# First sorting pass rebuilt per quad: ranks from matmul prefix counts with a biased Relu, 16-bit keys, and a re-interleaved schedule of counting, moving, feature splitting and gathering

A Trainium2 kernel in Tile, reviewed for correctness before it was run.

## The reference

~~~python
import numpy as np
def setup_inputs():
    num_nodes, num_edges, dim = 4096, 65536, 128
    src = np.random.randint(0, num_nodes, size=num_edges)
    dst = np.random.randint(0, num_nodes, size=num_edges)
    return {
        "node_features": np.random.randn(num_nodes, dim).astype(np.float32),
        "edge_index_src": src.astype(np.int32),
        "edge_index_dst": dst.astype(np.int32),
    }
def reference(node_features: np.ndarray, edge_index_src: np.ndarray,
              edge_index_dst: np.ndarray) -> np.ndarray:
    num_nodes, dim = node_features.shape
    output = np.zeros((num_nodes, dim), dtype=np.float32)
    for i in range(len(edge_index_src)):
        output[edge_index_dst[i]] += node_features[edge_index_src[i]]
    return output
import numpy as _np_drawn
_drawn = setup_inputs
def setup_inputs():
    _np_drawn.random.seed(219964988)
    return _drawn()
~~~

## The kernel before

This version passed the check below.

~~~python
from contextlib import ExitStack
import concourse.bass as bass
import concourse.tile as tile
from concourse import bass_utils, mybir
from concourse._compat import with_exitstack
from concourse.masks import make_identity, make_lower_triangular
P = 128
F32 = mybir.dt.float32
BF16 = mybir.dt.bfloat16
I32 = mybir.dt.int32
U16 = mybir.dt.uint16
OP = mybir.AluOpType
AX = mybir.AxisListType
NB = 32
NCH = 24
NJ = 22
NH = NCH // 2
NQ = NCH // 4
QH = NQ // 2
CODE0 = 0x2000
ROW0 = P + (CODE0 >> 7)
KG = 8
GROUPS = (4, 8, 8, 4)
GE = 2
GB = 6
@with_exitstack
def kernel_body(
    ctx: ExitStack,
    tc: tile.TileContext,
    node_features: bass.AP,
    edge_index_src: bass.AP,
    edge_index_dst: bass.AP,
    out: bass.AP,
):
    nc = tc.nc
    N, D = node_features.shape
    E = edge_index_src.shape[0]
    T = E // P
    src32 = edge_index_src.tensor.reshape([E]).bitcast(I32)
    dst32 = edge_index_dst.tensor.reshape([E]).bitcast(I32)
    cst = ctx.enter_context(tc.tile_pool(name="cst", bufs=1))
    flagp = ctx.enter_context(tc.tile_pool(name="flagp", bufs=1))
    dram = ctx.enter_context(tc.tile_pool(name="dram", bufs=1, space=bass.MemoryType.DRAM))
    fmax = flagp.tile([P, 8], F32, name="fmax")
    flag_i = flagp.tile([1, 1], I32, name="flag_i")
    x3d = dram.tile([ROW0 + N, 3 * P], BF16, name="x3d")
    ident = cst.tile([P, P], F32, name="ident")
    make_identity(nc, ident[:])
    with ExitStack() as fast:
        fast.enter_context(tc.manual_schedule())
        _fast(fast, tc, node_features, src32, dst32, out, ident, fmax, flag_i, x3d, T)
    over = nc.values_load(flag_i[0:1, 0:1], min_val=0, max_val=1)
    with tc.If(over > 0):
        _general(tc, node_features, edge_index_src, edge_index_dst, out, ident)
def _fast(ctx, tc, X, src32, dst32, out, ident, fmax, flag_i, x3d, T):
    nc = tc.nc
    V, S, G, PE = nc.vector, nc.scalar, nc.gpsimd, nc.tensor
    COPY = mybir.ActivationFunctionType.Copy
    sb1 = ctx.enter_context(tc.tile_pool(name="sb1", bufs=1))
    sb2 = ctx.enter_context(tc.tile_pool(name="sb2", bufs=2))
    xg = ctx.enter_context(tc.tile_pool(name="xg", bufs=GB))
    ps = ctx.enter_context(tc.tile_pool(name="ps", bufs=2, space=bass.MemoryType.PSUM))
    NT = NCH * NJ
    raw = sb1.tile([P, 7 * NT], I32, name="raw", tag="c1")
    rawd = raw[:, :2 * NT].rearrange("p (t w) -> p t w", w=2)
    raws = raw[:, 2 * NT:4 * NT].rearrange("p (t w) -> p t w", w=2)
    blk_i = raw[:, 4 * NT:5 * NT]
    code_i = raw[:, 5 * NT:6 * NT]
    sblk_i = raw[:, 6 * NT:]
    nc.sync.dma_start(out=rawd[:, :T, :], in_=bass.AP(dst32, 0, [[2 * T, P], [2, T], [1, 2]]))
    nc.scalar.dma_start(out=raws[:, :T, :], in_=bass.AP(src32, 0, [[2 * T, P], [2, T], [1, 2]]))
    V.memset(rawd[:, T:, :], 4096)
    V.memset(raws[:, T:, :], 0)
    NX = 4
    BX = NB // NX
    xf = []
    for i in range(NX):
        xf.append(xg.tile([P, BX, P], F32, name="xf", tag="xg"))
        nc.sync.dma_start(out=xf[i][:], in_=X[i * BX * P:(i + 1) * BX * P, :].rearrange(
            "(s p) f -> p s f", p=P))
    identb = sb1.tile([P, P], BF16, name="identb")
    before = sb1.tile([P, P], BF16, name="before")
    ones = sb1.tile([P, P], BF16, name="ones")
    upto = sb1.tile([P, P], BF16, name="upto")
    iota = sb1.tile([P, P], U16, name="iota")
    iotas = sb1.tile([P, P], U16, name="iotas")
    zrow = sb1.tile([P, 3 * P], BF16, name="zrow")
    V.tensor_copy(out=identb[:], in_=ident[:])
    G.memset(ones[:], 1.0)
    G.affine_select(out=before[:], in_=ones[:], pattern=[[1, P]], base=0,
                    channel_multiplier=-1, compare_op=OP.is_gt, fill=0.0)
    G.affine_select(out=upto[:], in_=ones[:], pattern=[[-1, P]], base=0,
                    channel_multiplier=1, compare_op=OP.is_ge, fill=0.0)
    G.iota(iota[:], pattern=[[1, P]], base=0, channel_multiplier=0)
    G.iota(iotas[:], pattern=[[1, P]], base=CODE0 >> 7, channel_multiplier=0)
    psi = ps.tile([P, 2, P // 2], I32, name="psi", tag="psi", bufs=1)
    V.tensor_copy(out=psi[:, 0], in_=iota[:].bitcast(I32))
    V.tensor_copy(out=psi[:, 1], in_=iotas[:].bitcast(I32))
    piota, piotas = psi[:, 0].bitcast(U16), psi[:, 1].bitcast(U16)
    G.memset(zrow[:], 0.0)
    nc.sync.dma_start(out=x3d[:P, :], in_=zrow[:])
    nc.sync.dma_start(out=x3d[P:ROW0, :], in_=zrow[:ROW0 - P, :])
    p2b = [sb1.tile([P, NCH, P], BF16, name=f"p2b{i}") for i in range(2)]
    for t in p2b:
        G.memset(t[:, :NH, 64:], 0.0)
        G.memset(t[:, NH:, :64], 0.0)
    d_lo = rawd[:, :, 0]
    s_lo = raws[:, :, 0]
    kdh = [sb1.tile([P, NJ, NH], BF16, name=f"kd{h}") for h in range(2)]
    kb = sb1.tile([P, NQ, NJ, 4], BF16, name="kb")
    ka = sb1.tile([P, NQ, NJ, 4], U16, name="ka")
    V.tensor_single_scalar(out=blk_i, in_=d_lo, scalar=7, op=OP.logical_shift_right)
    for h in range(2):
        V.tensor_copy(out=kdh[h][:], in_=blk_i.rearrange("p (j c) -> p j c", c=NCH)[
            :, :, h * NH:(h + 1) * NH])
    oh1 = [sb1.tile([P, NJ, QH, NB, 4], BF16, name=f"oh1{h}", tag=f"o{h}") for h in range(2)]
    def oh1s(h):
        for b in range(NB):
            V.tensor_single_scalar(
                out=oh1[h][:].rearrange("p j q b l -> p (j q) b l")[:, :, b, :],
                in_=kdh[h][:].rearrange("p j (q l) -> p (j q) l", l=4),
                scalar=float(b), op=OP.is_equal)
    oh1s(0)
    V.tensor_scalar(out=code_i, in0=s_lo, scalar1=127, scalar2=7,
                    op0=OP.bitwise_and, op1=OP.logical_shift_left)
    V.scalar_tensor_tensor(out=code_i, in0=d_lo, scalar=127, in1=code_i,
                           op0=OP.bitwise_and, op1=OP.bitwise_or)
    V.tensor_single_scalar(out=sblk_i, in_=s_lo, scalar=7, op=OP.logical_shift_right)
    oh1s(1)
    def by_quad(t):
        return t.rearrange("p (j q l) -> p q j l", q=NQ, l=4)
    x3 = sb1.tile([P, NB, 3, P], BF16, name="x3")
    def x_part(i, v):
        part = x3[:, i * BX:(i + 1) * BX, v, :]
        S.activation(out=part, in_=xf[i][:], func=COPY, scale=-1.0)
        if v < 2:
            G.dma_start(out=xf[i][:], in_=part, accum_op=OP.add)
        else:
            at = ROW0 + i * BX * P
            nc.sync.dma_start(
                out=x3d[at:at + BX * P, :].rearrange("(s p) w -> p s w", p=P),
                in_=x3[:, i * BX:(i + 1) * BX, :, :].rearrange("p s v f -> p s (v f)"))
    for i in range(NX):
        x_part(i, 0)
    S.activation(out=kb[:], in_=by_quad(sblk_i), func=COPY, bias=1.0)
    S.activation(out=ka[:], in_=by_quad(code_i), func=COPY, bias=float(CODE0))
    kab = ka[:].bitcast(BF16)
    cum1 = [sb1.tile([P, NJ, QH, NB, 4], BF16, name=f"cum1{h}", tag=f"c{h}") for h in range(2)]
    def flat(t):
        return t[:].rearrange("p j q b l -> p j (q b l)")
    psb1 = ps.tile([P, 512], F32, name="psb1", tag="psA", bufs=3)
    for j in range(NJ):
        PE.matmul(out=psb1[:, :384], lhsT=before[:], rhs=flat(oh1[0])[:, j],
                  start=j == 0, stop=j == NJ - 1)
    S.copy(out=flat(cum1[0])[:, 0], in_=psb1[:, :384])
    def counts():
        c, o = flat(cum1[1]), flat(oh1[1])
        for j in range(NJ):
            psc = ps.tile([P, 512], F32, name="psc", tag="psA", bufs=3)
            todo = [(before, o[:, j])]
            if j >= 1:
                todo.append((ones, o[:, j - 1]))
            if j >= 2:
                todo += [(upto, o[:, j - 2]), (identb, c[:, j - 2])]
            for i, (w, rhs) in enumerate(todo):
                PE.matmul(out=psc[:, :384], lhsT=w[:], rhs=rhs, start=i == 0,
                          stop=i == len(todo) - 1)
            S.copy(out=c[:, j], in_=psc[:, :384])
            yield
    counting = counts()
    v1 = {}
    def spread1(q):
        v1[q] = sb2.tile([P, NJ, 2, NB, 4], BF16, name="v1", tag="t1")
        for k, key in ((0, kab), (1, kb[:])):
            V.tensor_tensor(out=v1[q][:, :, k], in0=oh1[q // QH][:, :, q % QH],
                            in1=key[:, q, :, None, :].to_broadcast([P, NJ, NB, 4]), op=OP.mult)
            yield
    rank1 = [sb1.tile([P, QH, 4, NJ, 2], BF16, name=f"rank1{h}") for h in range(2)]
    HJ = NJ // 2
    def ranks(h):
        for i in range(2):
            js = slice(i * HJ, (i + 1) * HJ)
            V.tensor_tensor(out=cum1[h][:, js], in0=cum1[h][:, js], in1=oh1[h][:, js], op=OP.mult)
            psr = ps.tile([P, 512], F32, name="psr", tag="psA", bufs=3)
            for b in range(NB):
                PE.matmul(out=psr[:, :HJ * NH], lhsT=identb[:],
                          rhs=cum1[h][:, js, :, b, :].rearrange("p j q l -> p (j q) l"),
                          start=b == 0, stop=b == NB - 1)
            for k in range(2):
                S.copy(out=rank1[h][:, :, :, js, k],
                       in_=psr[:, :HJ * NH].rearrange("p (j q l) -> p q l j", q=QH, l=4))
    def place(q):
        at = (q % 2 * QH + q // 2) * 4
        return slice(at, at + 4)
    sa = sb1.tile([P, NCH, NB], BF16, name="sa")
    sbk = sb1.tile([P, NCH, NB], BF16, name="sbk")
    def onehot(dst, keys2, n, m=P, io=None):
        io = (piota if io is None else io)[:, None, :m].to_broadcast([P, n, m])
        V.tensor_tensor(
            out=dst.rearrange("p i (m k) -> p i m k", k=2),
            in0=io.rearrange("p i (m k) -> p i m k", k=2),
            in1=keys2[:, :, None, :].to_broadcast([P, n, m // 2, 2]), op=OP.is_equal)
    def move1(q, meanwhile=lambda: None):
        psm = ps.tile([P, 512], F32, name="psm", tag="misc", bufs=1)
        for l in range(4):
            if l % 2 == 0:
                p1 = sb2.tile([P, 2, NJ, P], BF16, name="p1", tag="t2")
            onehot(p1[:, l % 2], rank1[q // QH][:, q % QH, l], NJ)
            js = [j for j in range(NJ) if j * NCH + q * 4 + l < T]
            for j in js:
                PE.matmul(out=psm[:, l * 64:(l + 1) * 64], lhsT=p1[:, l % 2, j, :],
                          rhs=v1[q][:, j, :, :, l].rearrange("p k b -> p (k b)"),
                          start=j == js[0], stop=j == js[-1])
            if l == 1:
                meanwhile()
        pv = psm[:, :256].rearrange("p (l k b) -> p l k b", l=4, k=2)
        S.copy(out=sa[:, place(q), :], in_=pv[:, :, 0, :])
        S.copy(out=sbk[:, place(q), :], in_=pv[:, :, 1, :])
    gidx = sb1.tile([P, NCH, KG], I32, name="gidx")
    gkey = sb1.tile([P, NCH, KG, 2], U16, name="gkey")
    gslo = sb1.tile([P, NCH, KG], U16, name="gslo")
    def gather_keys(q):
        cs = place(q)
        code = sa[:, cs, :KG].bitcast(U16)
        V.tensor_single_scalar(out=gslo[:, cs, :], in_=code, scalar=7, op=OP.logical_shift_right)
        V.tensor_single_scalar(out=gkey[:, cs, :, :], scalar=127, op=OP.bitwise_and,
                               in_=code[:, :, :, None].to_broadcast([P, 4, KG, 2]))
        V.scalar_tensor_tensor(out=gidx[:, cs, :], in0=sbk[:, cs, :KG], scalar=float(P),
                               in1=gslo[:, cs, :], op0=OP.mult, op1=OP.add)
    rows, psg, done = {}, {}, []
    def gather(d, q):
        t = xg.tile([P, 4, 3 * P], BF16, name="rows", tag="xg")
        for l in range(4):
            G.indirect_dma_start(
                out=t[:, l, :], out_offset=None, in_=x3d[:, :],
                in_offset=bass.IndirectOffsetOnAxis(ap=gidx[:, place(q).start + l, d:d + 1],
                                                    axis=0))
        rows[d, q] = t
    def gather_sum(d, q):
        oh = sb2.tile([P, 4, P], BF16, name="ohg", bufs=6)
        onehot(oh[:], gkey[:, place(q), d, :], 4)
        if q == 0:
            psg[d] = ps.tile([P, 512], F32, name="psg", tag="pso" if d == 1 else "psg",
                             bufs=2 if d == 1 else 1)
        t = rows.pop((d, q))
        for l in range(4):
            PE.matmul(out=psg[d][:, :3 * P], lhsT=oh[:, l, :], rhs=t[:, l, :],
                      start=q == 0 and l == 0, stop=q == NQ - 1 and l == 3)
        if q == NQ - 1:
            done.append((d, psg.pop(d)))
    def finish():
        for d, pso in done:
            res = sb2.tile([P, P], F32, name="res")
            V.tensor_reduce(out=res[:], in_=pso[:, :3 * P].rearrange("p (v f) -> p f v", v=3),
                            op=OP.add, axis=AX.X, negate=True)
            nc.sync.dma_start(out=out[d * P:(d + 1) * P, :], in_=res[:])
        done.clear()
    order = [(d, q) for q in range(NQ) for d in range(GE)]
    order += [(d, q) for d in range(GE, KG) for q in range(NQ)]
    issued, summed, ready = 0, 0, 0
    def issue(n):
        nonlocal issued
        while issued < min(n, ready):
            gather(*order[issued])
            issued += 1
    def add_up(n):
        nonlocal summed
        while summed < min(n, ready):
            issue(summed + GB)
            gather_sum(*order[summed])
            summed += 1
    def serve(q):
        nonlocal ready
        gather_keys(q)
        ready = GE * (q + 1)
        issue(summed + GB)
    def spread(q):
        for _ in spread1(q):
            pass
    spread(0)
    c, o = flat(cum1[0]), flat(oh1[0])
    fill = spread1(1)
    for j in range(1, NJ):
        V.tensor_tensor(out=c[:, j], in0=c[:, j - 1], in1=o[:, j - 1], op=OP.add)
        if j % 8 == 4:
            next(fill, None)
    for j in range(NJ):
        next(counting)
        if j % 4 == 3 and j // 4 < NX:
            x_part(j // 4, 1)
    ranks(0)
    for i in range(NX):
        x_part(i, 2)
    move1(0)
    move1(1, lambda: serve(0))
    spread(2)
    move1(2, lambda: serve(1))
    spread(3)
    ranks(1)
    serve(2)
    spread(4)
    move1(3)
    add_up(1)
    move1(4, lambda: serve(3))
    spread(5)
    add_up(3)
    move1(5, lambda: serve(4))
    for h in range(2):
        V.tensor_reduce(out=fmax[:, h:h + 1],
                        in_=rank1[h][:, :, :, :, 0].rearrange("p q l j -> p (q l) j"),
                        op=OP.max, axis=AX.XY)
    first = [KG + sum(GROUPS[:g]) for g in range(len(GROUPS))]
    keys2 = {}
    def pass2(g):
        d0, gd = first[g], GROUPS[g]
        g4 = gd // 4
        shape = [P, NCH, g4, NB, 4]
        if g == 0:
            both = sb1.tile([P, 2] + shape[1:], BF16, name="vc2", tag="o1")
            v2, cum2 = both[:, 0], both[:, 1]
            oh2 = sb1.tile(shape, BF16, name="oh2", tag="o0")[:]
        else:
            oh2 = sb1.tile(shape, BF16, name="oh2", tag="c0")[:]
            v2 = sb1.tile(shape, BF16, name="v2", tag="c1")[:]
            cum2 = sb1.tile(shape, BF16, name="cum2", tag="o0")[:]
        ds = slice(d0, d0 + gd)
        W = NB * gd
        def flat2(t):
            return t.rearrange("p c i s k -> p c (i s k)")
        for s in range(NB):
            V.tensor_single_scalar(
                out=oh2[:, :, :, s, :], in_=sbk[:, :, ds].rearrange("p c (i k) -> p c i k", k=4),
                scalar=float(s + 1), op=OP.is_equal)
        yield
        psb = ps.tile([P, 512], F32, name="psb", tag="misc", bufs=1)
        for h in range(2):
            for c in range(NH):
                PE.matmul(out=psb[:, h * W:(h + 1) * W], lhsT=before[:],
                          rhs=flat2(oh2)[:, h * NH + c], start=c == 0, stop=c == NH - 1)
        for h in range(2):
            S.copy(out=flat2(cum2)[:, h * NH], in_=psb[:, h * W:(h + 1) * W])
        yield
        for i in range(g4):
            V.tensor_tensor(out=v2[:, :, i], in0=oh2[:, :, i], op=OP.mult,
                            in1=sa[:, :, None, d0 + 4 * i:d0 + 4 * i + 4].to_broadcast(
                                [P, NCH, NB, 4]))
        cums = flat2(cum2).rearrange("p (h c) w -> p h c w", h=2)
        ohs2 = flat2(oh2).rearrange("p (h c) w -> p h c w", h=2)
        for c in range(1, NH):
            V.tensor_tensor(out=cums[:, :, c], in0=cums[:, :, c - 1], in1=ohs2[:, :, c - 1],
                            op=OP.add)
        yield
        yield
        V.tensor_tensor(out=flat2(cum2), in0=flat2(cum2), in1=flat2(oh2), op=OP.mult)
        yield
        psr = ps.tile([P, 512], F32, name="psr2", tag="misc", bufs=1)
        for s in range(NB):
            PE.matmul(out=psr[:, :NCH * gd], lhsT=identb[:],
                      rhs=cum2[:, :, :, s, :].rearrange("p c i k -> p (c i) k"),
                      start=s == 0, stop=s == NB - 1)
        rank2 = sb2.tile([P, gd, NCH, 2], BF16, name="rank2")
        for k in range(2):
            S.copy(out=rank2[:, :, :, k],
                   in_=psr[:, :NCH * gd].rearrange("p (c d) -> p d c", d=gd))
        yield
        pa = sb2.tile([P, gd, NB], BF16, name="pa")
        slo2 = sb2.tile([P, gd, NB, 2], U16, name="slo2")
        dlo2 = sb2.tile([P, gd, NB, 2], U16, name="dlo2")
        keys2[g] = (slo2, dlo2)
        per = 2 if g == 0 else gd
        ps2 = None
        for i in range(0, gd, 2):
            for d in range(i, i + 2):
                for h in range(2):
                    cs = slice(h * NH, (h + 1) * NH)
                    onehot(p2b[d % 2][:, cs, h * 64:h * 64 + 64], rank2[:, d, cs], NH, 64)
            yield
            if i % per == 0:
                ps2 = ps.tile([P, 512], F32, name="ps2", tag="misc", bufs=1)
            for d in range(i, i + 2):
                for c in range(NCH):
                    PE.matmul(out=ps2[:, d % per * NB:(d % per + 1) * NB],
                              lhsT=p2b[d % 2][:, c, :], rhs=v2[:, c, d // 4, :, d % 4],
                              start=c == 0, stop=c == NCH - 1)
            if (i + 2) % per == 0:
                ds = slice(i + 2 - per, i + 2)
                S.copy(out=pa[:, ds], in_=ps2[:, :per * NB].rearrange("p (d s) -> p d s", d=per))
            yield
            if (i + 2) % per == 0:
                pau = pa[:, ds].bitcast(U16).rearrange("p d s -> p (d s)")[:, :, None].to_broadcast(
                    [P, per * NB, 2])
                V.tensor_single_scalar(out=slo2[:, ds].rearrange("p d s k -> p (d s) k"), in_=pau,
                                       scalar=7, op=OP.logical_shift_right)
                V.tensor_single_scalar(out=dlo2[:, ds].rearrange("p d s k -> p (d s) k"), in_=pau,
                                       scalar=127, op=OP.bitwise_and)
        V.tensor_reduce(out=fmax[:, 2 + g:3 + g], in_=rank2[:, :, :, 0], op=OP.max, axis=AX.XY)
    def onehots(g, i):
        oh = sb2.tile([P, 2, NB, P], BF16, name="oh", tag="t2")
        for k, io in ((0, piotas), (1, piota)):
            onehot(oh[:, k], keys2[g][k][:, i], NB, io=io)
        return oh[:, 0], oh[:, 1]
    def blocks(k, oh, a):
        psa = ps.tile([P, 512], F32, name="psa", tag="psA", bufs=3)
        for i in range(4):
            s = k * 4 + i
            PE.matmul(out=psa[:, i * P:(i + 1) * P], lhsT=oh[0][:, s, :], rhs=oh[1][:, s, :],
                      start=True, stop=True)
        S.copy(out=a[:, k * 4:k * 4 + 4, :], in_=psa[:].rearrange("p (s m) -> p s m", s=4))
    def product(k, a, pso):
        for s in range(k * 4, k * 4 + 4):
            PE.matmul(out=pso[:, :3 * P], lhsT=a[:, s, :],
                      rhs=x3[:, s, :, :].rearrange("p v f -> p (v f)"),
                      start=s == 0, stop=s == NB - 1)
    def on(g, n=1):
        for _ in range(n):
            next(gens.get(g, iter(())), None)
    gens = {g: pass2(g) for g in range(len(GROUPS))}
    on(0)
    on(0)
    on(1)
    serve(5)
    on(1)
    on(0, 3)
    on(0)
    on(1)
    add_up(7)
    on(0)
    on(0)
    on(1, 2)
    on(0)
    ready = len(order)
    add_up(9)
    prev = None
    n0 = summed
    slot, slots = 0, sum(GROUPS)
    for g, gd in enumerate(GROUPS):
        for i in range(gd):
            oh = onehots(g, i)
            finish()
            if (g, i) == (0, 0):
                on(0)
                on(0)
            on(g + 1)
            a = sb2.tile([P, NB, P], BF16, name="a", tag="t1")
            pso = ps.tile([P, 512], F32, name="pso", tag="pso")
            for k in range(8):
                blocks(k, oh, a)
                if prev is not None:
                    product(k, prev[1], prev[2])
            if prev is not None:
                done.append((prev[0], prev[2]))
            on(g + 1)
            if g == 0 and i in (1, 2):
                on(g + 1, 2)
            slot += 1
            add_up(n0 + (len(order) - n0) * slot // slots)
            prev = (first[g] + i, a, pso)
        on(g + 1, 99)
    finish()
    for k in range(8):
        product(k, prev[1], prev[2])
    done.append((prev[0], prev[2]))
    finish()
    V.tensor_single_scalar(out=fmax[:, :2], in_=fmax[:, :2], scalar=-64.0, op=OP.add)
    fall = sb1.tile([P, 1], F32, name="fall")
    V.tensor_reduce(out=fall[:], in_=fmax[:, :2 + len(GROUPS)], op=OP.max, axis=AX.X)
    psf = ps.tile([P, 512], F32, name="psf", tag="misc", bufs=1)
    PE.transpose(out=psf[:1, :P], in_=fall[:], identity=ident[:])
    fone = sb1.tile([1, 1], F32, name="fone")
    V.tensor_reduce(out=fone[:], in_=psf[:1, :P], op=OP.max, axis=AX.X)
    V.tensor_single_scalar(out=flag_i[:], in_=fone[:], scalar=63.5, op=OP.is_gt)
def _general(tc, X, edge_src, edge_dst, out, ident):
    nc = tc.nc
    N, D = X.shape
    E = edge_src.shape[0]
    with ExitStack() as ctx:
        sb = ctx.enter_context(tc.tile_pool(name="gsb", bufs=1))
        ps = ctx.enter_context(tc.tile_pool(name="gps", bufs=1, space=bass.MemoryType.PSUM))
        strictL = sb.tile([P, P], F32, name="strictL")
        make_lower_triangular(nc, strictL[:], val=1.0, diag=False)
        zt = sb.tile([P, D], F32, name="zt")
        nc.vector.memset(zt[:], 0.0)
        for i in range(N // P):
            nc.gpsimd.dma_start(out=out[i * P:(i + 1) * P, :], in_=zt[:])
        idx = []
        for name, e in (("src", edge_src), ("dst", edge_dst)):
            h = e.tensor.reshape([E]).bitcast(I32)
            idx.append(bass.AP(h, 0, [[2 * P, E // P], [2, P], [1, 1]]))
        with tc.For_i(0, E // P, 1) as j:
            src_col = sb.tile([P, 1], I32, name="src_col")
            dst_col = sb.tile([P, 1], I32, name="dst_col")
            nc.gpsimd.dma_start(out=src_col[:], in_=idx[0][bass.ds(j, 1)].rearrange("o p w -> (o p) w"))
            nc.gpsimd.dma_start(out=dst_col[:], in_=idx[1][bass.ds(j, 1)].rearrange("o p w -> (o p) w"))
            rows = sb.tile([P, D], F32, name="rows")
            nc.gpsimd.indirect_dma_start(
                out=rows[:], out_offset=None, in_=X[:, :],
                in_offset=bass.IndirectOffsetOnAxis(ap=src_col[:, :1], axis=0))
            dst_f = sb.tile([P, 1], F32, name="dst_f")
            nc.vector.tensor_copy(out=dst_f[:], in_=dst_col[:])
            dst_t = ps.tile([P, P], F32, name="dst_t")
            nc.tensor.transpose(out=dst_t[:], in_=dst_f[:].to_broadcast([P, P]), identity=ident[:])
            dst_row = sb.tile([P, P], F32, name="dst_row")
            nc.vector.tensor_copy(out=dst_row[:], in_=dst_t[:])
            same = sb.tile([P, P], F32, name="same")
            nc.vector.tensor_tensor(out=same[:], in0=dst_f[:].to_broadcast([P, P]),
                                    in1=dst_row[:], op=OP.is_equal)
            earlier = sb.tile([P, P], F32, name="earlier")
            nc.vector.tensor_tensor(out=earlier[:], in0=same[:], in1=strictL[:], op=OP.mult)
            cnt = sb.tile([P, 1], F32, name="cnt")
            nc.vector.tensor_reduce(out=cnt[:], in_=earlier[:], op=OP.add, axis=AX.X)
            first = sb.tile([P, 1], F32, name="first")
            nc.vector.tensor_single_scalar(out=first[:], in_=cnt[:], scalar=0.0, op=OP.is_equal)
            sums = ps.tile([P, D], F32, name="sums")
            nc.tensor.matmul(out=sums[:], lhsT=same[:], rhs=rows[:], start=True, stop=True)
            m = sb.tile([P, D], F32, name="m")
            nc.vector.tensor_copy(out=m[:], in_=sums[:])
            use_f = sb.tile([P, 1], F32, name="use_f")
            nc.vector.tensor_scalar(out=use_f[:], in0=dst_f[:], scalar1=float(-N), scalar2=None,
                                    op0=OP.add)
            nc.vector.tensor_scalar(out=use_f[:], in0=use_f[:], scalar1=first[:, :1],
                                    scalar2=float(N), op0=OP.mult, op1=OP.add)
            use = sb.tile([P, 1], I32, name="use")
            nc.vector.tensor_copy(out=use[:], in_=use_f[:])
            nc.gpsimd.indirect_dma_start(
                out=out[:, :], out_offset=bass.IndirectOffsetOnAxis(ap=use[:, :1], axis=0),
                in_=m[:], in_offset=None, compute_op=OP.add, bounds_check=N - 1,
                oob_is_err=False)
_INS = ['node_features', 'edge_index_src', 'edge_index_dst']
_OUTS = [((4096, 128), 'float32')]
def kernel(**inputs):
    import numpy as _np
    import concourse.bacc as _bacc
    import concourse.tile as _tile
    from concourse import mybir as _mybir
    from concourse.bass_utils import run_bass_kernel_spmd as _run
    nc = _bacc.Bacc("TRN2", target_bir_lowering=False, num_devices=1)
    arrays, args = {}, []
    for name in _INS:
        a = _np.ascontiguousarray(inputs[name])
        if a.dtype.kind in "iu":
            a = a.astype(_np.int64)
        arrays[f"in_{name}_dram"] = a
        args.append(nc.dram_tensor(f"in_{name}_dram", a.shape, _mybir.dt.from_np(a.dtype), kind="ExternalInput").ap())
    for i, (shape, dtype) in enumerate(_OUTS):
        dt = _mybir.dt.from_np(_np.dtype(dtype))
        args.append(nc.dram_tensor(f"out_{i}_dram", shape, dt, kind="ExternalOutput").ap())
    with _tile.TileContext(nc) as tc:
        kernel_body(tc, *args)
    r = _run(nc, [arrays], core_ids=[0])
    got = tuple(r.results[0][f"out_{i}_dram"] for i in range(len(_OUTS)))
    return got[0]
~~~

## The change

The change replaces the two-half counting pass with six independent quads. For each quad, one-hots are built with a single `onehot`, per-step totals are summed on the TensorEngine and scanned on the VectorEngine. Ranks then come from a prefix matmul whose diagonal adds 4096, so one Relu with bias -4096 both masks and evacuates them. Keys stay 16-bit, and counting, the bf16 splitting of the features and the gathers are interleaved with `move1` so that the engines overlap.

~~~diff
--- before.py
+++ after.py
@@ -18,8 +18,9 @@
 NQ = NCH // 4
 QH = NQ // 2
 CODE0 = 0x2000
 ROW0 = P + (CODE0 >> 7)
+BIG = 4096.0
 KG = 8
 GROUPS = (4, 8, 8, 4)
 GE = 2
 GB = 6
@@ -40,9 +41,9 @@
     dst32 = edge_index_dst.tensor.reshape([E]).bitcast(I32)
     cst = ctx.enter_context(tc.tile_pool(name="cst", bufs=1))
     flagp = ctx.enter_context(tc.tile_pool(name="flagp", bufs=1))
     dram = ctx.enter_context(tc.tile_pool(name="dram", bufs=1, space=bass.MemoryType.DRAM))
-    fmax = flagp.tile([P, 8], F32, name="fmax")
+    fmax = flagp.tile([P, 16], F32, name="fmax")
     flag_i = flagp.tile([1, 1], I32, name="flag_i")
     x3d = dram.tile([ROW0 + N, 3 * P], BF16, name="x3d")
     ident = cst.tile([P, P], F32, name="ident")
     make_identity(nc, ident[:])
@@ -55,19 +56,19 @@
 def _fast(ctx, tc, X, src32, dst32, out, ident, fmax, flag_i, x3d, T):
     nc = tc.nc
     V, S, G, PE = nc.vector, nc.scalar, nc.gpsimd, nc.tensor
     COPY = mybir.ActivationFunctionType.Copy
+    RELU = mybir.ActivationFunctionType.Relu
     sb1 = ctx.enter_context(tc.tile_pool(name="sb1", bufs=1))
     sb2 = ctx.enter_context(tc.tile_pool(name="sb2", bufs=2))
     xg = ctx.enter_context(tc.tile_pool(name="xg", bufs=GB))
     ps = ctx.enter_context(tc.tile_pool(name="ps", bufs=2, space=bass.MemoryType.PSUM))
     NT = NCH * NJ
-    raw = sb1.tile([P, 7 * NT], I32, name="raw", tag="c1")
+    raw = sb1.tile([P, 5 * NT], I32, name="raw", tag="c1")
     rawd = raw[:, :2 * NT].rearrange("p (t w) -> p t w", w=2)
     raws = raw[:, 2 * NT:4 * NT].rearrange("p (t w) -> p t w", w=2)
-    blk_i = raw[:, 4 * NT:5 * NT]
-    code_i = raw[:, 5 * NT:6 * NT]
-    sblk_i = raw[:, 6 * NT:]
+    code_i = raw[:, 4 * NT:].bitcast(U16)[:, :NT]
+    sblk_i = raw[:, 4 * NT:].bitcast(U16)[:, NT:]
     nc.sync.dma_start(out=rawd[:, :T, :], in_=bass.AP(dst32, 0, [[2 * T, P], [2, T], [1, 2]]))
     nc.scalar.dma_start(out=raws[:, :T, :], in_=bass.AP(src32, 0, [[2 * T, P], [2, T], [1, 2]]))
     V.memset(rawd[:, T:, :], 4096)
     V.memset(raws[:, T:, :], 0)
@@ -80,18 +81,20 @@
             "(s p) f -> p s f", p=P))
     identb = sb1.tile([P, P], BF16, name="identb")
     before = sb1.tile([P, P], BF16, name="before")
     ones = sb1.tile([P, P], BF16, name="ones")
-    upto = sb1.tile([P, P], BF16, name="upto")
+    early = sb1.tile([P, P], BF16, name="early")
+    minus = sb1.tile([P, 1], F32, name="minus")
     iota = sb1.tile([P, P], U16, name="iota")
     iotas = sb1.tile([P, P], U16, name="iotas")
     zrow = sb1.tile([P, 3 * P], BF16, name="zrow")
     V.tensor_copy(out=identb[:], in_=ident[:])
     G.memset(ones[:], 1.0)
     G.affine_select(out=before[:], in_=ones[:], pattern=[[1, P]], base=0,
                     channel_multiplier=-1, compare_op=OP.is_gt, fill=0.0)
-    G.affine_select(out=upto[:], in_=ones[:], pattern=[[-1, P]], base=0,
-                    channel_multiplier=1, compare_op=OP.is_ge, fill=0.0)
+    G.affine_select(out=early[:], in_=before[:], pattern=[[1, P]], base=0,
+                    channel_multiplier=-1, compare_op=OP.not_equal, fill=BIG)
+    G.memset(minus[:], -BIG)
     G.iota(iota[:], pattern=[[1, P]], base=0, channel_multiplier=0)
     G.iota(iotas[:], pattern=[[1, P]], base=CODE0 >> 7, channel_multiplier=0)
     psi = ps.tile([P, 2, P // 2], I32, name="psi", tag="psi", bufs=1)
     V.tensor_copy(out=psi[:, 0], in_=iota[:].bitcast(I32))
@@ -103,33 +106,32 @@
     p2b = [sb1.tile([P, NCH, P], BF16, name=f"p2b{i}") for i in range(2)]
     for t in p2b:
         G.memset(t[:, :NH, 64:], 0.0)
         G.memset(t[:, NH:, :64], 0.0)
-    d_lo = rawd[:, :, 0]
-    s_lo = raws[:, :, 0]
-    kdh = [sb1.tile([P, NJ, NH], BF16, name=f"kd{h}") for h in range(2)]
-    kb = sb1.tile([P, NQ, NJ, 4], BF16, name="kb")
-    ka = sb1.tile([P, NQ, NJ, 4], U16, name="ka")
-    V.tensor_single_scalar(out=blk_i, in_=d_lo, scalar=7, op=OP.logical_shift_right)
-    for h in range(2):
-        V.tensor_copy(out=kdh[h][:], in_=blk_i.rearrange("p (j c) -> p j c", c=NCH)[
-            :, :, h * NH:(h + 1) * NH])
-    oh1 = [sb1.tile([P, NJ, QH, NB, 4], BF16, name=f"oh1{h}", tag=f"o{h}") for h in range(2)]
-    def oh1s(h):
-        for b in range(NB):
-            V.tensor_single_scalar(
-                out=oh1[h][:].rearrange("p j q b l -> p (j q) b l")[:, :, b, :],
-                in_=kdh[h][:].rearrange("p j (q l) -> p (j q) l", l=4),
-                scalar=float(b), op=OP.is_equal)
-    oh1s(0)
-    V.tensor_scalar(out=code_i, in0=s_lo, scalar1=127, scalar2=7,
-                    op0=OP.bitwise_and, op1=OP.logical_shift_left)
-    V.scalar_tensor_tensor(out=code_i, in0=d_lo, scalar=127, in1=code_i,
-                           op0=OP.bitwise_and, op1=OP.bitwise_or)
-    V.tensor_single_scalar(out=sblk_i, in_=s_lo, scalar=7, op=OP.logical_shift_right)
-    oh1s(1)
+    NL = NJ * 4
+    d_lo = raw[:, :2 * NT].bitcast(U16).rearrange("p (t w) -> p t w", w=4)[:, :, 0]
+    s_lo = raw[:, 2 * NT:4 * NT].bitcast(U16).rearrange("p (t w) -> p t w", w=4)[:, :, 0]
+    kd = [sb1.tile([P, NL, 2], U16, name=f"kd{q}") for q in range(NQ)]
+    kb = sb1.tile([P, NQ, NL, 2], BF16, name="kb")
+    ka = sb1.tile([P, NQ, NL, 2], U16, name="ka")
+    kab = ka[:].bitcast(BF16)
     def by_quad(t):
         return t.rearrange("p (j q l) -> p q j l", q=NQ, l=4)
+    def dst_keys(q):
+        V.tensor_single_scalar(
+            out=kd[q][:].rearrange("p (j l) k -> p j l k", l=4),
+            in_=by_quad(d_lo)[:, q, :, :, None].to_broadcast([P, NJ, 4, 2]),
+            scalar=7, op=OP.logical_shift_right)
+    def codes():
+        V.tensor_scalar(out=code_i, in0=s_lo, scalar1=127, scalar2=7,
+                        op0=OP.bitwise_and, op1=OP.logical_shift_left)
+        V.scalar_tensor_tensor(out=code_i, in0=d_lo, scalar=127, in1=code_i,
+                               op0=OP.bitwise_and, op1=OP.bitwise_or)
+        V.tensor_single_scalar(out=sblk_i, in_=s_lo, scalar=7, op=OP.logical_shift_right)
+        for t, v, bias in ((ka, code_i, CODE0), (kb, sblk_i, 1)):
+            for k in range(2):
+                S.activation(out=t[:, :, :, k].rearrange("p q (j l) -> p q j l", l=4),
+                             in_=by_quad(v), func=COPY, bias=float(bias))
     x3 = sb1.tile([P, NB, 3, P], BF16, name="x3")
     def x_part(i, v):
         part = x3[:, i * BX:(i + 1) * BX, v, :]
         S.activation(out=part, in_=xf[i][:], func=COPY, scale=-1.0)
@@ -139,81 +141,82 @@
             at = ROW0 + i * BX * P
             nc.sync.dma_start(
                 out=x3d[at:at + BX * P, :].rearrange("(s p) w -> p s w", p=P),
                 in_=x3[:, i * BX:(i + 1) * BX, :, :].rearrange("p s v f -> p s (v f)"))
-    for i in range(NX):
-        x_part(i, 0)
-    S.activation(out=kb[:], in_=by_quad(sblk_i), func=COPY, bias=1.0)
-    S.activation(out=ka[:], in_=by_quad(code_i), func=COPY, bias=float(CODE0))
-    kab = ka[:].bitcast(BF16)
-    cum1 = [sb1.tile([P, NJ, QH, NB, 4], BF16, name=f"cum1{h}", tag=f"c{h}") for h in range(2)]
-    def flat(t):
-        return t[:].rearrange("p j q b l -> p j (q b l)")
-    psb1 = ps.tile([P, 512], F32, name="psb1", tag="psA", bufs=3)
-    for j in range(NJ):
-        PE.matmul(out=psb1[:, :384], lhsT=before[:], rhs=flat(oh1[0])[:, j],
-                  start=j == 0, stop=j == NJ - 1)
-    S.copy(out=flat(cum1[0])[:, 0], in_=psb1[:, :384])
-    def counts():
-        c, o = flat(cum1[1]), flat(oh1[1])
-        for j in range(NJ):
-            psc = ps.tile([P, 512], F32, name="psc", tag="psA", bufs=3)
-            todo = [(before, o[:, j])]
-            if j >= 1:
-                todo.append((ones, o[:, j - 1]))
-            if j >= 2:
-                todo += [(upto, o[:, j - 2]), (identb, c[:, j - 2])]
-            for i, (w, rhs) in enumerate(todo):
-                PE.matmul(out=psc[:, :384], lhsT=w[:], rhs=rhs, start=i == 0,
-                          stop=i == len(todo) - 1)
-            S.copy(out=c[:, j], in_=psc[:, :384])
-            yield
-    counting = counts()
-    v1 = {}
-    def spread1(q):
-        v1[q] = sb2.tile([P, NJ, 2, NB, 4], BF16, name="v1", tag="t1")
-        for k, key in ((0, kab), (1, kb[:])):
-            V.tensor_tensor(out=v1[q][:, :, k], in0=oh1[q // QH][:, :, q % QH],
-                            in1=key[:, q, :, None, :].to_broadcast([P, NJ, NB, 4]), op=OP.mult)
-            yield
-    rank1 = [sb1.tile([P, QH, 4, NJ, 2], BF16, name=f"rank1{h}") for h in range(2)]
-    HJ = NJ // 2
-    def ranks(h):
-        for i in range(2):
-            js = slice(i * HJ, (i + 1) * HJ)
-            V.tensor_tensor(out=cum1[h][:, js], in0=cum1[h][:, js], in1=oh1[h][:, js], op=OP.mult)
-            psr = ps.tile([P, 512], F32, name="psr", tag="psA", bufs=3)
-            for b in range(NB):
-                PE.matmul(out=psr[:, :HJ * NH], lhsT=identb[:],
-                          rhs=cum1[h][:, js, :, b, :].rearrange("p j q l -> p (j q) l"),
-                          start=b == 0, stop=b == NB - 1)
-            for k in range(2):
-                S.copy(out=rank1[h][:, :, :, js, k],
-                       in_=psr[:, :HJ * NH].rearrange("p (j q l) -> p q l j", q=QH, l=4))
-    def place(q):
-        at = (q % 2 * QH + q // 2) * 4
-        return slice(at, at + 4)
-    sa = sb1.tile([P, NCH, NB], BF16, name="sa")
-    sbk = sb1.tile([P, NCH, NB], BF16, name="sbk")
+    oh1, sums, rank1, v1 = {}, {}, {}, {}
     def onehot(dst, keys2, n, m=P, io=None):
         io = (piota if io is None else io)[:, None, :m].to_broadcast([P, n, m])
         V.tensor_tensor(
             out=dst.rearrange("p i (m k) -> p i m k", k=2),
             in0=io.rearrange("p i (m k) -> p i m k", k=2),
             in1=keys2[:, :, None, :].to_broadcast([P, n, m // 2, 2]), op=OP.is_equal)
-    def move1(q, meanwhile=lambda: None):
+    def oh1q(q):
+        return oh1[q // 2][:, q % 2]
+    def oh1s(q):
+        if q % 2 == 0:
+            oh1[q // 2] = sb1.tile([P, 2, NL, NB], BF16, name="oh1", tag=f"o{q // 2}")
+        onehot(oh1q(q), kd[q][:], NL, NB)
+        pst = ps.tile([P, 512], F32, name="pst", tag="pso")
+        for j in range(NJ):
+            PE.matmul(out=pst[:, j:j + 1],
+                      lhsT=oh1q(q)[:, 4 * j:4 * j + 4, :].rearrange("p l b -> p (l b)"),
+                      rhs=ones[:, :1], start=True, stop=True)
+        sums[q] = pst
+    def scan(q):
+        pst = sums[q]
+        sums[q] = sb2.tile([P, NJ], BF16, name="sums")
+        V.tensor_tensor_scan(out=sums[q][:], data0=ones[:, :NJ], data1=pst[:, :NJ], initial=0.0,
+                             op0=OP.mult, op1=OP.add)
+    def counts(q):
+        cum = sb1.tile([P, NB, NL], BF16, name="cum", tag=f"c{q % 2}")
+        for j0 in range(0, NJ, 4):
+            n = min(4, NJ - j0)
+            psc = ps.tile([P, 512], F32, name="psc", tag="psA", bufs=3)
+            PE.matmul(out=psc[:, :n * P], lhsT=early[:],
+                      rhs=oh1q(q)[:, 4 * j0:4 * (j0 + n), :].rearrange("p t b -> p (t b)"),
+                      start=True, stop=j0 + n == 1)
+            for j in range(max(j0, 1), j0 + n):
+                PE.matmul(out=psc[:, (j - j0) * P:(j - j0 + 1) * P],
+                          lhsT=sums[q][:, j - 1:j].to_broadcast([P, P]), rhs=identb[:],
+                          start=False, stop=j == j0 + n - 1)
+            S.activation(out=cum[:, :, 4 * j0:4 * (j0 + n)], func=RELU, bias=minus[:],
+                         in_=psc[:, :n * P].rearrange("p (t b) -> p b t", b=NB))
+            yield
+        psr = ps.tile([P, 512], F32, name="psr", tag="pso")
+        for b in range(NB):
+            PE.matmul(out=psr[:, :NL], lhsT=identb[:], rhs=cum[:, b, :],
+                      start=b == 0, stop=b == NB - 1)
+        rank1[q] = sb1.tile([P, 4, NJ, 2], BF16, name=f"rank1{q}")
+        for k in range(2):
+            S.copy(out=rank1[q][:, :, :, k], in_=psr[:, :NL].rearrange("p (j l) -> p l j", l=4))
+    def count(q, n=99):
+        for _ in range(n):
+            next(counting[q], None)
+    counting = [counts(q) for q in range(NQ)]
+    def spread1(q):
+        v1[q] = sb2.tile([P, NL, 2, NB], BF16, name="v1", tag="t1")
+        for k, key in ((0, kab), (1, kb[:])):
+            V.tensor_tensor(
+                out=v1[q][:, :, k, :].rearrange("p t (b k) -> p t b k", k=2),
+                in0=oh1q(q).rearrange("p t (b k) -> p t b k", k=2),
+                in1=key[:, q, :, None, :].to_broadcast([P, NL, NB // 2, 2]), op=OP.mult)
+    def place(q):
+        at = (q % 2 * QH + q // 2) * 4
+        return slice(at, at + 4)
+    sa = sb1.tile([P, NCH, NB], BF16, name="sa")
+    sbk = sb1.tile([P, NCH, NB], BF16, name="sbk")
+    def move1(q, meanwhile=lambda i: None):
         psm = ps.tile([P, 512], F32, name="psm", tag="misc", bufs=1)
         for l in range(4):
             if l % 2 == 0:
                 p1 = sb2.tile([P, 2, NJ, P], BF16, name="p1", tag="t2")
-            onehot(p1[:, l % 2], rank1[q // QH][:, q % QH, l], NJ)
-            js = [j for j in range(NJ) if j * NCH + q * 4 + l < T]
-            for j in js:
+            n = len([j for j in range(NJ) if j * NCH + q * 4 + l < T])
+            onehot(p1[:, l % 2, :n], rank1[q][:, l, :n], n)
+            meanwhile(l)
+            for j in range(n):
                 PE.matmul(out=psm[:, l * 64:(l + 1) * 64], lhsT=p1[:, l % 2, j, :],
-                          rhs=v1[q][:, j, :, :, l].rearrange("p k b -> p (k b)"),
-                          start=j == js[0], stop=j == js[-1])
-            if l == 1:
-                meanwhile()
+                          rhs=v1[q][:, 4 * j + l].rearrange("p k b -> p (k b)"),
+                          start=j == 0, stop=j == n - 1)
         pv = psm[:, :256].rearrange("p (l k b) -> p l k b", l=4, k=2)
         S.copy(out=sa[:, place(q), :], in_=pv[:, :, 0, :])
         S.copy(out=sbk[:, place(q), :], in_=pv[:, :, 1, :])
     gidx = sb1.tile([P, NCH, KG], I32, name="gidx")
@@ -276,54 +279,61 @@
         issue(summed + GB)
     def spread(q):
         for _ in spread1(q):
             pass
-    spread(0)
-    c, o = flat(cum1[0]), flat(oh1[0])
-    fill = spread1(1)
-    for j in range(1, NJ):
-        V.tensor_tensor(out=c[:, j], in0=c[:, j - 1], in1=o[:, j - 1], op=OP.add)
-        if j % 8 == 4:
-            next(fill, None)
-    for j in range(NJ):
-        next(counting)
-        if j % 4 == 3 and j // 4 < NX:
-            x_part(j // 4, 1)
-    ranks(0)
-    for i in range(NX):
-        x_part(i, 2)
-    move1(0)
-    move1(1, lambda: serve(0))
-    spread(2)
-    move1(2, lambda: serve(1))
-    spread(3)
-    ranks(1)
-    serve(2)
-    spread(4)
-    move1(3)
-    add_up(1)
-    move1(4, lambda: serve(3))
-    spread(5)
-    add_up(3)
-    move1(5, lambda: serve(4))
-    for h in range(2):
-        V.tensor_reduce(out=fmax[:, h:h + 1],
-                        in_=rank1[h][:, :, :, :, 0].rearrange("p q l j -> p (q l) j"),
-                        op=OP.max, axis=AX.XY)
+    for q in range(3):
+        dst_keys(q)
+    oh1s(0)
+    codes()
+    oh1s(1)
+    x_part(0, 0)
+    scan(0)
+    count(0)
+    x_part(1, 0)
+    for q in range(3, NQ):
+        dst_keys(q)
+    scan(1)
+    oh1s(2)
+    spread1(0)
+    x_part(2, 0)
+    count(1)
+    x_part(3, 0)
+    scan(2)
+    def during(q):
+        def step(l):
+            if q + 2 < NQ:
+                count(q + 2, 2 if l < 3 else 99)
+            if l < NX and q in (0, 1):
+                x_part(l, q + 1)
+        return step
+    for q in range(NQ):
+        move1(q, during(q))
+        if q + 3 < NQ:
+            oh1s(q + 3)
+        if q + 1 < NQ:
+            spread1(q + 1)
+        if q + 3 < NQ:
+            scan(q + 3)
+        if q < NQ - 1:
+            serve(q)
+        if q >= 3:
+            add_up(2 * q - 5)
+    for q in range(NQ):
+        V.tensor_reduce(out=fmax[:, q:q + 1], in_=rank1[q][:, :, :, 0], op=OP.max, axis=AX.XY)
     first = [KG + sum(GROUPS[:g]) for g in range(len(GROUPS))]
     keys2 = {}
     def pass2(g):
         d0, gd = first[g], GROUPS[g]
         g4 = gd // 4
         shape = [P, NCH, g4, NB, 4]
         if g == 0:
-            both = sb1.tile([P, 2] + shape[1:], BF16, name="vc2", tag="o1")
+            both = sb1.tile([P, 2] + shape[1:], BF16, name="vc2", tag="o0")
             v2, cum2 = both[:, 0], both[:, 1]
-            oh2 = sb1.tile(shape, BF16, name="oh2", tag="o0")[:]
+            oh2 = sb1.tile(shape, BF16, name="oh2", tag="o1")[:]
         else:
             oh2 = sb1.tile(shape, BF16, name="oh2", tag="c0")[:]
             v2 = sb1.tile(shape, BF16, name="v2", tag="c1")[:]
-            cum2 = sb1.tile(shape, BF16, name="cum2", tag="o0")[:]
+            cum2 = sb1.tile(shape, BF16, name="cum2", tag="o1")[:]
         ds = slice(d0, d0 + gd)
         W = NB * gd
         def flat2(t):
             return t.rearrange("p c i s k -> p c (i s k)")
@@ -392,9 +402,9 @@
                 V.tensor_single_scalar(out=slo2[:, ds].rearrange("p d s k -> p (d s) k"), in_=pau,
                                        scalar=7, op=OP.logical_shift_right)
                 V.tensor_single_scalar(out=dlo2[:, ds].rearrange("p d s k -> p (d s) k"), in_=pau,
                                        scalar=127, op=OP.bitwise_and)
-        V.tensor_reduce(out=fmax[:, 2 + g:3 + g], in_=rank2[:, :, :, 0], op=OP.max, axis=AX.XY)
+        V.tensor_reduce(out=fmax[:, NQ + g:NQ + 1 + g], in_=rank2[:, :, :, 0], op=OP.max, axis=AX.XY)
     def onehots(g, i):
         oh = sb2.tile([P, 2, NB, P], BF16, name="oh", tag="t2")
         for k, io in ((0, piotas), (1, piota)):
             onehot(oh[:, k], keys2[g][k][:, i], NB, io=io)
@@ -460,11 +470,11 @@
     for k in range(8):
         product(k, prev[1], prev[2])
     done.append((prev[0], prev[2]))
     finish()
-    V.tensor_single_scalar(out=fmax[:, :2], in_=fmax[:, :2], scalar=-64.0, op=OP.add)
+    V.tensor_single_scalar(out=fmax[:, :NQ], in_=fmax[:, :NQ], scalar=-64.0, op=OP.add)
     fall = sb1.tile([P, 1], F32, name="fall")
-    V.tensor_reduce(out=fall[:], in_=fmax[:, :2 + len(GROUPS)], op=OP.max, axis=AX.X)
+    V.tensor_reduce(out=fall[:], in_=fmax[:, :NQ + len(GROUPS)], op=OP.max, axis=AX.X)
     psf = ps.tile([P, 512], F32, name="psf", tag="misc", bufs=1)
     PE.transpose(out=psf[:1, :P], in_=fall[:], identity=ident[:])
     fone = sb1.tile([1, 1], F32, name="fone")
     V.tensor_reduce(out=fone[:], in_=psf[:1, :P], op=OP.max, axis=AX.X)
~~~

## The check

The check is the build for the chip, then a run in the instruction-level simulator with its race detector on. The run must end, and the outputs must be finite and agree with the reference within bounds. The ways it can end:

A. it passes
B. a data race: two accesses to the same memory (SBUF, PSUM or DRAM) that nothing orders, a PSUM bank conflict among them
C. a semaphore race: a wait that different increments can meet, or an increment or clear that is not ordered with a wait and can change what the wait sees
D. deadlock or hang: instructions wait on each other for ever, whether the build finds the cycle, the simulator stops, or the run times out
E. NaN or inf turns up in an output or on the way
F. wrong values: finite, but they differ from the reference by more than the check allows
G. a read of memory that was never written or still holds another tile's data, or an access out of bounds
H. the build refuses the kernel: no space, an operand or instruction that the hardware rules do not allow, or a check of the builder such as low-precision accumulation
I. the chip stops the program with an error

## The review, before the run

**SBUF tags.** `raw` and `cum` for odd quads share `c1`. The last reads of `raw` are `dst_keys(3..5)` and `codes()`, and both are issued before `count(1)` first writes that slot. `o0` to `o2` hold 11264-byte one-hots. Pass 2 reuses `o0` and `o1` at 12288 bytes, and the swap of the two tags is consistent. Total space falls. `sums` has at most two live tiles. Safe.

**PSUM.** The tags add up to 1+3+1+1+2 = 8 banks. `pst` and `psr` now rotate in `pso`: pst0, pst1, psr0 (after `scan(0)`), pst2 (after `scan(1)`), psr1, and so on. `psr` for quad 5 ends inside `move1(3)`. `psg[1]` first takes a `pso` slot in `add_up(3)` at q=4. There are never more than two live.

**Engine order.** `scan(0)` on Vector waits only for matmuls whose one-hots precede it on Vector. `count(q+2)` inside `move1(q)` has its scan behind it. No cycle found. `spread` would now iterate over None, but nothing calls it.

**Rank arithmetic.** `early` is 1 above the diagonal and 4096 on it. PSUM therefore holds earlier-partition count + 4096·onehot, plus `sums[:, j-1]` through the identity. Relu(x-4096) gives the rank where the one-hot is 1 and 0 elsewhere, exactly in fp32. The first matmul covers all `n*P` columns with start, and the later ones accumulate into subsets of them. That is legal under the Trainium skill, "PSUM — Partial Sum Buffer", because the written bits are already set there. Column block j=0 gets no stop of its own, but the bank's group is closed by a later matmul.

**Layouts.** `d_lo` is every fourth u16 of the int64 data. The pad 4096>>7 = 32 matches no block. Codes reach 8192+16383, which fits U16. `n` is 22 for q<2 and 21 otherwise, which matches t<512. `fmax` uses 10 of its 16 columns.

**Builder rules.** `tensor_tensor_scan` writes BF16 from an fp32 PSUM input; a precision check there is a small risk. The broadcast `lhsT` and the U16 bit operations look legal.

**DRAM tile `x3d`: the place that deserves the least trust.** Its rows from `ROW0` = 192 up are written only by `x_part(i, 2)`, in the branch `nc.sync.dma_start(out=x3d[at:at + BX * P, :]...)`. Before the change, all four of those calls preceded `move1(0)`, and `serve(0)` ran inside `move1(1)`.

Now `during(q)` issues `x_part(l, q + 1)`. Part 1 runs inside `move1(0)`, and part 2, the x3d store, runs inside `move1(1)`. The main loop calls `serve(q)` right after `move1(q)`, so `serve(0)` comes before any part-2 store.

In `serve(0)`, `ready` = 2 and `issue(0 + 6)` runs to min(6, 2) = 2. That issues `gather(0,0)` and `gather(1,0)`, eight indirect DMAs from `x3d[:, :]`. Four `xf` tiles plus these two fill the six `xg` slots exactly, so no slot wait holds them back.

Tile derives dependencies from code order. The only earlier writes to `x3d` are the two zero-row stores. The later feature stores become writes that wait for the gathers, so no race is reported; the order is simply the wrong one.

The gathered row is (sblk+1)·128 + 64 + slo = 192 + src, so every real edge hits a row that was never written. The simulator fills such memory with NaN. `gather_sum` multiplies those rows by a one-hot, and 0·NaN is NaN, so `psg[0]` and `psg[1]` become NaN. Output rows 0 to 255 follow, unless a check on the way stops the run first. From `serve(1)` on, the x3d stores precede the gathers, so only quad 0 at d = 0 and 1 is bad.

Nothing in the code closes this. The question is only whether it is reported as NaN or as an unwritten read. `x3d` is a DRAM tile whose unwritten bytes read as NaN, so NaN is likelier. Issuing part 2 before the first gather, for instance by starting `serve` after `move1(1)`, would restore the order.

Chances: A 3%, B 2%, C 1%, D 2%, E 70%, F 4%, G 13%, H 4%, I 1%.

Forecast: E

## The result

The version produced NaN or inf.

~~~text
NonfiniteError: x3d_65 has 38016 nan elements, 77.34375% of the runs that the gather moves
~~~

## The repair

A later version passed the same check. Against the failing version:

~~~diff
--- before.py
+++ after.py
@@ -313,7 +313,9 @@
             spread1(q + 1)
         if q + 3 < NQ:
             scan(q + 3)
-        if q < NQ - 1:
+        if q == 1:
+            serve(0)
+        if 1 <= q < NQ - 1:
             serve(q)
         if q >= 3:
             add_up(2 * q - 5)
~~~

## Why

The fault is the place of the first `serve` relative to the stores that fill the DRAM tile `x3d`.

The feature rows of `x3d`, from `ROW0` = 128 + 64 = 192 upward, have one writer: the `v == 2` branch of `x_part`, `nc.sync.dma_start(out=x3d[at:at + BX * P, :]...`. The only other writes are the two `zrow` stores, which cover rows 0 to 191.

In the kernel before the change, the loop calling `x_part(i, 2)` stood ahead of `move1(0)`, and `serve(0)` ran inside `move1(1, lambda: serve(0))`. Every row was therefore stored before any gather in code order.

In the failing version, `during(q)` runs `x_part(l, q + 1)` for `q in (0, 1)`. Part 1 falls in `move1(0)`, and part 2, with the stores, falls in `move1(1)`. The loop, however, calls `serve(q)` under `if q < NQ - 1:` after `move1(q)` and before `move1(q + 1)`.

At q = 0, `serve(0)` sets `ready` = 2, and `issue(0 + 6)` issues `gather(0, 0)` and `gather(1, 0)`. Those are eight indirect DMAs from `x3d[:, :]`, all written in code before the stores. Dependencies follow code order, so these gathers have no earlier feature store to wait for. Four `xf` tiles and two `rows` tiles fit the six slots of `xg`, so no slot wait delays them either.

The tool's numbers fit. One indirect DMA moves 128 rows of 3·128 = 384 elements. 38016 / 384 = 99 rows, and 99 / 128 = 77.34375%.

A filled slot has index (sblk + 1)·128 + 64 + slo = 192 + src, which is a row not yet written. An empty slot has code 0 and block 0, hence index 0, which is a zeroed row. In quad 0 each chunk holds 22·128 = 2816 edges over 32 blocks, about 88 per block. So 99 filled and 29 empty slots are plausible for random input. The exact count was not recomputed from the seed (not run).

The repair changes only the place of the first call, `serve(0)`. `if q == 1: serve(0)` moves the first gathers behind `move1(1)`, within which all four `x_part(l, 2)` calls are made. `if 1 <= q < NQ - 1: serve(q)` keeps the other quads where they were.

The gathers now come after the stores in code order and depend on them. `serve(0)` then `serve(1)` leaves `ready` at 2 and then 4, and `issue` works through `order` in the same sequence. `add_up` still starts at q = 3.

This is a cure, not a silencing: the rows are written before they are read, nothing is merely prefilled, and the repaired version passed the same check, output comparison included.

The new rank arithmetic, the PSUM rotation, the 16-bit keys and the tag swaps are untouched by the repair. They passed with it, so they have no part in this failure.

The message does not say which of the eight gathers raised the error. The message names only `x3d_65`.

## On a chip

Yes, it can do harm by the code's own order: the early gathers would fetch whatever HBM bytes the `x3d` allocation held, and quad 0's share of output blocks 0 and 1 would be summed from them. Whether that shows as NaN, as finite wrong values or, by chance, not at all depends on those leftover bytes, about which nothing is shown.

## The review in hindsight

The review was right in cause and letter. The deciding step was to ask who writes the rows of `x3d` that the gather indexes, and then to compare code positions: "so `serve(0)` comes before any part-2 store." Counting `ready` = 2 and `issue(0 + 6)` showed that gathers really are issued at that point. Counting the six `xg` slots ruled out a slot wait that might have delayed them.

The review also separated this from a race: later stores become writes that wait for the gathers, so the order is fixed but wrong. Its suggested remedy, starting `serve` after `move1(1)`, is where the repair put it.

One prediction came later in the chain than the actual stop. It followed the NaN into `psg[0]`, `psg[1]` and the output, while the run ended at the gather's own source. The review allowed for that with "unless a check on the way stops the run first".

## What to carry to other kernels

When a change re-interleaves producers and consumers, list for each shared buffer the last call that writes it and the first call that reads it, and compare their positions in code order, helper callbacks and loop trips included. Dependencies tracked from code order cannot make a reader wait for a store that is written after it. A DRAM scratch tile that is partly prefilled deserves this check by row range, since the zeroed rows here say nothing about the indexed ones.
